# A change to a kernel

A Trainium2 kernel in raw Bass. Each change is traced through the code before it is run; then its result is given, and at the end why.

## The inputs

From the reference program:

~~~python
D_MODEL = 1024
BATCH = 1
SEQ = 256
DEPTH = 2
N_EVEN = (DEPTH + 1) // 2
N_ODD = DEPTH // 2
DIFF_HEADS = 4
DIFF_QK_DIM = 64
DIFF_V_DIM = 2 * DIFF_QK_DIM
ATTN_Q_BLOCK = 128
MOBA_HEADS = 4
MOBA_HEAD_DIM = 128
MOBA_BLOCK = 256
MOBA_TOPK = 3
MOBA_Q_CHUNK = 64
DIFF_QK_W = DIFF_HEADS * 2 * DIFF_QK_DIM
DIFF_V_W = DIFF_HEADS * DIFF_V_DIM
MOBA_W = MOBA_HEADS * MOBA_HEAD_DIM
HY_IN_W = 2 * DIFF_QK_W + DIFF_V_W + 3 * MOBA_W
HY_MIX_W = DIFF_V_W + MOBA_W
GLA_HEADS = 4
GLA_K_W = D_MODEL // 2
GLA_V_W = D_MODEL
GLA_DK = GLA_K_W // GLA_HEADS
GLA_DV = GLA_V_W // GLA_HEADS
GLA_GATE_RANK = 16
GLA_GATE_NORM = 16.0
GLA_CHUNK = 64
GLA_IN_W = 2 * GLA_K_W + 2 * GLA_V_W + GLA_GATE_RANK
D_FF = 4 * D_MODEL
ROPE_THETA = 10000.0
LN_EPS = 1e-5
RMS_EPS = 1e-5
DEEPNORM_ALPHA = (2 * DEPTH) ** 0.25
DEEPNORM_BETA = (8 * DEPTH) ** -0.25
N_MIXERS = 2
N_ATTN_LAYERS = (DEPTH + 1) // 2
N_POOL_LAYERS = DEPTH // 2
GRID_W = 64
EPS = 1e-6
HEAD_DIM = 64
N_KV_HEADS = 4
def setup_inputs(seed=0):
    out = dict(first_inputs(seed))
    for name, value in second_inputs(seed + 1).items():
        if name != "x":
            out[name + "_2"] = value
    return out
def setup_inputs(seed=0):
    import zlib
    import numpy as np
    out = dict(_drawn_inputs(seed))
    spreads = {}
    factors = {'diff_subln': 8.0,
     'gla_b_gate': 8.0,
     'gla_norm': 8.0,
     'attn_norm_2': 3.687,
     'attn_q_gain_2': 8.0,
     'attn_k_gain_2': 7.687,
     'xattn_norm_2': 7.551,
     'mem_norm_2': 5.282,
     'ffn_conv_b_2': 2.941}
    for name, (base, spread) in spreads.items():
        noise = np.random.default_rng([zlib.crc32(name.encode()), seed]).standard_normal(out[name].shape)
        drawn = base * np.exp(spread * noise) if base else spread * noise
        out[name] = jnp.asarray(drawn.astype(out[name].dtype))
    for name, factor in factors.items():
        out[name] = (out[name] * factor).astype(out[name].dtype)
    return out
~~~

## The kernel

This version passes the check below. Parts that the changes do not touch are left out, as marked.

~~~python
from contextlib import ExitStack
import numpy as np
import concourse.bass as bass
from concourse import mybir
from concourse.alu_op_type import AluOpType as ALU
ACT = mybir.ActivationFunctionType
AX = mybir.AxisListType.X
F32 = mybir.dt.float32
F32R = mybir.dt.float32r
BF16 = mybir.dt.bfloat16
U8 = mybir.dt.uint8
P = 128
# ... lines 13 to 121 left out
def build(nc, d):
    st, S = plan()
    out = d["out"]
    with ExitStack() as ctx:
# ... lines 126 to 218 left out
        def halves(b):
            return [pall[:, b:b + 2, k * T:(k + 1) * T] for k in range(2)]
        def tr_bank(t, half, base=0, pairs=None):
# ... lines 222 to 266 left out
        blk_odd = sem("blk_odd")
# ... lines 268 to 345 left out
        HY_PAIRS = []
        for t in range(TT):
            HY_PAIRS += [("diff", t, h) for h in range(4)] + [("moba", t, j) for j in range(2)]
        QK_PAIRS = [("gqa", t, j) for t in range(TT) for j in range(4)]
        XA_PAIRS = [("x", t, j) for j in range(2) for t in range(TT)]
        Q_HY, Q_QK = 0, len(HY_PAIRS)
# ... lines 352 to 555 left out
        def _(act):
# ... lines 557 to 586 left out
            def copy_low(stage, j, dst, bank, scale=1.0):
                act.wait_ge(slab_used, stage.s0 + j + 1)
                nc.scalar.activation(dst, halves(bank)[1], ACT.Copy, scale=scale).then_inc(q_low, 1)
# ... lines 590 to 592 left out
            def splits(stage, a, b):
                for j in range(a, b):
                    split(stage.s0 + j + LOOKAHEAD)
# ... lines 596 to 605 left out
            def mem_prep(l):
                if l:
                    act.wait_ge(slab_used, st["fillF"].s0 + 2)
                for half in range(2):
                    act.wait_ge(mem_normed, 2 * l + half + 1)
                    part = slice(4 * half, 4 * half + 4)
                    nc.scalar.activation(mT[:, part, 0, :], mem[l][:, part, :], ACT.Copy).then_inc(mem_hi, 1)
# ... lines 613 to 638 left out
            def blocks(base, fills, bank=4, fs=None):
                for f in fs or range(0, len(fills), 2):
# ... lines 641 to 650 left out
                    ins.then_inc(blk_odd if f % 2 else blk_even, 1)
            def softmax(pairs, q0, beside=None, before=None):
                def copy_pT(q):
                    kind, t, j = pairs[q - q0]
                    if kind != "diff":
                        return
                    w = width(kind, t)
                    act.wait_ge(pT_ready, q + 1)
                    if q >= 2:
                        act.wait_ge(pv_done, q - 1)
                    nc.scalar.activation(ar(HY_PT, 2, CH)[:, q % 2, 0:w], ps[ring(kind) + q % 2][:, 0:w], ACT.Copy).then_inc(wT_copied, 1)
                for q, (kind, t, j) in enumerate(pairs, q0):
                    w = width(kind, t)
                    pa, pt = pbuf(kind)
                    c = cols(kind, j)
                    act.wait_ge(nb_ready, q + 1)
                    if q >= 2:
                        act.wait_ge(pT_ready, q - 1)
                    for u in range(2):
                        sc = score_bank(kind, (q - q0) % ring(kind), w)
                        ins = nc.scalar.activation(ar(pa, 2, 2, T)[:, q % 2, u, 0:w], sc[:, u, :], ACT.Exp,
                                                   bias=nb[:, t, c + u:c + u + 1], accum_out=rs[:, t, c + u:c + u + 1])
                    ins.then_inc(exp_done, 1)
                    if before:
                        before(q - q0)
                    if q > q0:
                        copy_pT(q - 1)
                    if beside:
                        beside(q - q0)
            def ffn(name, base):
# ... lines 681 to 683 left out
                def group(g, i=None):
                    up = s0 + 2 * g - 1 if g else s0
                    act.wait_ge(slab_used, at(i, TURN, up + 1))
                    nc.scalar.activation(r[:, g % 2].rearrange("p (a t) -> p a t", t=T), halves(2 * (g % 2))[1], ACT.Copy).then_inc(up_low, 1)
# ... lines 688 to 704 left out
            def conv(name, l, base, cbase):
# ... lines 706 to 717 left out
                def group(g, i=None):
# ... lines 719 to 725 left out
                    nc.scalar.activation(u[:, 0], halves(0)[1], ACT.Copy).then_inc(up_low, 1)
# ... lines 727 to 734 left out
                    nc.scalar.activation(u[:, 1], halves(2)[1], ACT.Copy).then_inc(up_low, 1)
                    mid(1, cv[:, g % 2], FT2 + 2 * g, 2 * g + 1, i)
                    split(up + 1 + LOOKAHEAD, i, 12)
                    if g == CV_GROUPS - 1:
                        act.wait_ge(tail_sq, l + 1)
                        nc.scalar.activation(hh[:, g % 2, 0, :], h[:, g % 2, 0:T], ACT.Copy).then_inc(tail_hi, 1)
                        act.wait_ge(hid_sq, base + g + 1)
                        nc.scalar.activation(hh[:, g % 2, 1, :], h[:, g % 2, T:2 * T], ACT.Copy).then_inc(hid_hi, 1)
                    else:
                        act.wait_ge(hid_sq, at(i, 4, base + g + 1))
                        nc.scalar.activation(hh[:, g % 2, :, :].rearrange("p k t -> p (k t)"), h[:, g % 2, :], ACT.Copy).then_inc(hid_hi, 1)
                    if 0 < g < CV_GROUPS - 1:
                        split(up + 2 + LOOKAHEAD, i, 12)
                group(0)
                n = (CV_GROUPS - 1) // 4
                with act.Fori(0, n) as i:
                    for g in range(1, 5):
                        group(g, i)
                for g in range(1 + 4 * n, CV_GROUPS):
                    group(g)
                splits(stage, 3 * CV_GROUPS - 2, 3 * CV_GROUPS)
            def x_hi(q):
                act.wait_ge(xt_loaded[q], 16)
                nc.scalar.activation(xh[:, 2 * q:2 * q + 2, :], x_in[:, 2 * q:2 * q + 2, :], ACT.Copy).then_inc(xh_done, 1)
            def quarter_split(q):
                part = slice(q * CH, (q + 1) * CH)
                act.wait_ge(raw_loaded[0] if q == 3 else quarter_loaded[q], 16)
                nc.scalar.activation(wh[:, 0, part], raw[:, 0, part], ACT.Copy).then_inc(wh_ready if q == 3 else quarter_hi, 1)
            def half_split(h):
                part = slice(h * SLAB // 2, (h + 1) * SLAB // 2)
                act.wait_ge(raw_loaded[1] if h else half_loaded, 16)
                nc.scalar.activation(wh[:, 1, part], raw[:, 1, part], ACT.Copy).then_inc(wh_ready if h else half_hi, 1)
            for half in range(2):
                x_hi(half)
                quarter_split(2 * half)
                quarter_split(2 * half + 1)
            for half in range(2):
                x_hi(2 + half)
                half_split(half)
            nc.scalar.dma_start(ident, d["c_table"][:, C_IDENT:C_IDENT + P]).then_inc(ident_loaded, 16)
            nc.scalar.dma_start(con[:, C_MASK:C_ROPE_D], d["c_table"][:, C_MASK:C_ROPE_D]).then_inc(con_loaded, 16)
            split(2)
            nc.scalar.dma_start(con[:, C_ROPE_D:C_ALL], d["c_table"][:, C_ROPE_D:C_ALL]).then_inc(rope_loaded, 16)
            g = st["hy_in"]
            nat = ar(A_NAT, TT, 3072)
            def copy_nat(c, ts=range(TT)):
                copy_a(g, (c, 2 * c), lambda t: nat[:, t, c * CH:(c + 1) * CH], base=4 if c == 5 else 0,
                       scale={0: SCALE["diff"], 2: SCALE["moba"]}.get(c, 1.0), ts=ts)
            for c in range(5):
                splits(g, 2 * c, 2 * c + 2)
                if c == 4:
                    act.wait_ge(mem_sent, 1)
                    nc.scalar.activation(rrow[:, :], ps[4][:, 0:T], ACT.Copy).then_inc(mem_rows, 1)
                copy_nat(c)
                if c == 3:
                    mem_gain(0, 0)
                    mem_gain(0, 1)
                if c == 2:
                    rms_stats(mem_nat, nat_loaded, lambda t: 16, junk=pall[:, 4:8, :].rearrange("p (t a) n -> p t (a n)", a=2))
            act.wait_ge(lam_sum, 1)
            nc.scalar.activation(lam[:, 0:2], lam[:, 2:4], ACT.Exp).then_inc(lam_exp, 1)
# ... lines 796 to 802 stand in the diff
                nc.scalar.activation(ar(HY_SQ, TT, CH)[:, t, :], ps[out_bank("diff", t, 0)][:, :], ACT.Square).then_inc(sq_done, 1)
            def block_heads(heads):
                act.wait_ge(moba_sums, 1)
                act.wait_ge(pv_done, Q_HY + 6)
                for h in heads:
                    ins = nc.scalar.activation(xn[:, 0, CH + h * P:CH + (h + 1) * P], ps[out_bank("moba", 0, 0)][:, h * P:(h + 1) * P], ACT.Copy,
                                               scale=rr[:, 0, 8 + h:9 + h])
                if h == 3:
                    ins.then_inc(moba_free, 1)
            def beside_hy(k):
                if k == 6:
# ... lines 814 to 820 stand in the diff
            prep("hy_out", ts=(1,))
            splits(st["hy_out"], 1, 4)
            splits(st["fillA"], 0, 1)
            prep("ffn0")
            fill_out("A")
            ffn("ffn0", 0)
            ln_squares(0)
            prep("gla", ts=(0,))
            splits(st["ffn0"], 2 * SQ_GROUPS - 1, 2 * SQ_GROUPS)
            prep("gla", ts=(1,))
            fill_out("B")
            splits(st["fillB"], 0, 1)
            g = st["gla"]
            splits(g, 0, 1)
            act.wait_ge(slab_used, g.s0 + 1)
            for r in (0, 64):
                ins = nc.scalar.activation(hlow[r:r + 32, :], bank2(2)[r:r + 32, 1, :], ACT.Copy)
            ins.then_inc(bank_free, 1)
            def qk_copy(j):
                splits(g, 1 + j, 2 + j)
                copy_low(g, 1 + j, qk[:, 2 * j:2 * j + 2, :], 2 * (j % 2), P ** -0.5 if j < 2 else 1.0)
            qk_copy(0)
            for t in range(TT):
                act.wait_ge(z_ready, t + 1)
                step(nc.scalar.activation(gTmp[:, t, :], ps[4 + t][:, :], ACT.Abs))
                step(nc.scalar.activation(gTmp[:, t, :], gTmp[:, t, :], ACT.Exp, scale=-1.0))
                nc.scalar.activation(gTmp[:, t, :], gTmp[:, t, :], ACT.Ln, bias=1.0).then_inc(ln_done, 1)
            for j in (1, 2):
                qk_copy(j)
            act.wait_ge(kv_stored, 16 * 2)
            for t in range(TT):
                act.wait_ge(b_ready, t + 1)
                nc.scalar.activation(ar(GL_B, 4, T)[:, :, t * P:(t + 1) * P], bank4(6 + t), ACT.Copy).then_inc(b_copied, 1)
            qk_copy(3)
            def exps(lv):
                act.wait_ge(d_ready, lv)
                E = gE[:, lv % 2]
                if lv <= len(LEVELS):
                    nc.scalar.activation(E, E, ACT.Exp).then_inc(e_ready, 1)
                else:
                    nc.scalar.activation(E[:, :, 0:P], E[:, :, 0:P], ACT.Exp)
                    nc.scalar.activation(E[:, :, P:T], ar(GL_B, 4, T)[:, :, P:T], ACT.Exp).then_inc(e_ready, 1)
            exps(1)
            for k in range(8):
                splits(g, 5 + k, 6 + k)
                if k < 7:
                    exps(k + 2)
                if k % 2:
                    c = k // 2
                    copy_a(g, (c, 5 + 2 * c), lambda t: ar(A_NAT, TT, 2048)[:, t, c * CH:(c + 1) * CH])
            for t in range(TT):
                rv = ar(A_NAT, TT, 2048)[:, t, D:2 * D]
                act.wait_ge(bank_free, g.f0 + 4 + 5 + 8)
                nc.scalar.activation(rv, rv, ACT.Silu).then_inc(r_act, 1)
                if t == 0:
                    act.wait_ge(lv_ready, 17)
                    nc.scalar.activation(ar(GL_A01, 4, P), bank4(4), ACT.Copy).then_inc(a01_done, 1)
            for t in range(TT):
                act.wait_ge(go_ready, t + 1)
                for hp in range(2):
# ... lines 881 to 965 left out
            mem_prep(1)
# ... lines 967 to 970 left out
            for l in range(2):
# ... lines 972 to 977 left out
                def queries(j):
                    act.wait_ge(slab_used, g.s0 + j + 1)
                    nc.scalar.activation(q_hi[:, 2 * j:2 * j + 2, :], halves(2 * j)[0], ACT.Copy, scale=SCALE["x"]).then_inc(q_low, 1)
# ... lines 981 to 1061 left out
                    rms_stats(X, x_ready, x_at("pool"))
                    nc.scalar.activation(lam[:, 0:1], lam[:, 1:2], ACT.Exp, scale=0.0)
                    splits(g, 3, 4)
                    mem_values(0)
                    splits(g, 4, 5)
                    prep("xq1")
                    splits(g, 5, 6)
                    mem_values(1)
            rms_stats(X, x_ready, x_at("conv1"), (0,))
            act.wait_ge(last_half, 1)
            nc.scalar.activation(xn[:, 1, 0:CH], X[:, 1, 0:CH], ACT.Square, scale=D ** -0.5, accum_out=var[:, 1, 0:1])
            act.wait_ge(x_ready, x_count("conv1"))
            nc.scalar.activation(xn[:, 1, CH:D], X[:, 1, CH:D], ACT.Square, scale=D ** -0.5, accum_out=var[:, 1, 1:2]).then_inc(var_ready, 1)
        @block.vector
        def _(dve):
            order = [0]
            def step(ins):
                order[0] += 1
                ins.then_inc(dve_order, 1)
            def sync():
                dve.wait_ge(dve_order, order[0])
            def gate_low(s):
                high, whole = [v.rearrange("p (k n) -> p k n", n=T)[:, :, 0:P].rearrange("p k (a r) -> p k a r", a=2)
                               for v in (wh[:, s % RING, :], raw[:, s % LOWS, :])]
                nc.vector.tensor_tensor(high[:, :, :, 16:32], whole[:, :, :, 16:32], high[:, :, :, 0:16].bitcast(F32), ALU.subtract).then_inc(wl_ready, 1)
            def split(s, i=None, dstep=0):
                if s >= S:
                    return
                dve.wait_ge(wh_ready, at(i, dstep, s + 1))
                if s == st["gla"].s0:
                    gate_low(s)
                    return
                nc.vector.tensor_tensor(wl[:, s % LOWS, :], raw[:, s % LOWS, :], wh[:, s % RING, :].bitcast(F32), ALU.subtract)\
                    .then_inc(wl_ready, 1)
            def splits(stage, a, b):
                for j in range(a, b):
                    split(stage.s0 + j + LOOKAHEAD)
            def prep(name, base=0, ts=range(TT)):
                for t in ts:
                    for half in range(2):
                        dve.wait_ge(xh_done, 4 * PREPS.index(name) + 2 * t + half + 1)
                        part = slice(4 * half, 4 * half + 4), slice(t * P, (t + 1) * P)
                        dst, src, hi = xl[:, part[0], part[1]], bank4(tr_bank(t, half, base, name)), xh[:, part[0], part[1]].bitcast(F32)
                        if name == "hy_out" and half == 0:
                            nc.vector.scalar_tensor_tensor(dst, src, subln[:, 0:1], hi, ALU.mult, ALU.subtract).then_inc(bank_free, 1)
                        else:
                            nc.vector.tensor_tensor(dst, src, hi, ALU.subtract).then_inc(bank_free, 1)
            def add_low(k, dst, bank, scale=1.0):
                dve.wait_ge(q_low, k + 1)
                nc.vector.scalar_tensor_tensor(dst, halves(bank)[0], scale, dst, ALU.mult, ALU.add).then_inc(bank_free, 1)
            def gain(name):
                if name == "attn_norm":
                    dve.wait_ge(at_gain_loaded, 16)
                    return at_gain
                k = GK[name]
                dve.wait_ge(gain_loaded[k % 2], 16 * (k // 2 + 1))
                return gains[:, k % 2, :]
            def mem_apply(l):
                dve.wait_ge(mem_rows, 1)
                for half in range(2):
# ... lines 1122 to 1129 stand in the diff
            def ln_part(c, t, wait_ct, base=0):
                cs = slice(c * CH, (c + 1) * CH)
                wait_ct(c, t)
                step(nc.vector.scalar_tensor_tensor(X[:, t, cs], X[:, t, cs], ALPHA, ps[base + 2 * c + t][:, :], ALU.mult, ALU.add))
                sync()
                step(nc.vector.bn_stats(bst[:, t, c, :], X[:, t, cs]))
                if c == 1:
                    sync()
                    nc.vector.bn_aggr(mv[:, t, :], bst[:, t, :, :].rearrange("p c s -> p (c s)")).then_inc(var_ready, 1)
            def ln_center(kind, l, t):
                gg = gain(f"ln_{kind}_g{l}")
                dve.wait_ge(var_ready, norm_count(f"ln_{kind}{l}", t))
                step(nc.vector.scalar_tensor_tensor(X[:, t, :], X[:, t, :], mv[:, t, 0:1], gg, ALU.subtract, ALU.mult))
            def ln_scale(kind, l, t):
                bb = gain(f"ln_{kind}_b{l}")
                sync()
                dve.wait_ge(rstd_ready, norm_count(f"ln_{kind}{l}", t))
                nc.vector.scalar_tensor_tensor(X[:, t, :], X[:, t, :], rstd[:, t, 0:1], bb, ALU.mult, ALU.add).then_inc(x_ready, 1)
            def ln_mix(l, stage):
                w = wait_a(stage)
                if l == 0:
                    dve.wait_ge(x_loaded[0], 16)
                    dve.wait_ge(x_loaded[1], 16)
                ln_part(0, 0, w), ln_part(1, 0, w)
                ln_center("mix", l, 0), ln_scale("mix", l, 0)
                splits(stage, 1, 2)
                ln_part(0, 1, w)
                splits(stage, 2, 3)
                ln_part(1, 1, w)
                ln_center("mix", l, 1), ln_scale("mix", l, 1)
            def ln_ffn(l, f):
                w = wait_ffn(st[f"ffn{l}"].s0 + 2 * SQ_GROUPS, f)
                gg, bb = gain(f"ln_ffn_g{l}"), gain(f"ln_ffn_b{l}")
                def summed(t, c):
                    cs = slice(c * CH, (c + 1) * CH)
                    step(nc.vector.scalar_tensor_tensor(X[:, t, cs], X[:, t, cs], ALPHA, ps[4 + 2 * c + t][:, :], ALU.mult, ALU.add,
                                                        accum_out=lnsum[:, t, c:c + 1]))
                def centred(t):
                    sync()
                    nc.vector.tensor_scalar(nmean[:, t:t + 1], lnsum[:, t, 0:1], lnsum[:, t, 1:2], -1.0 / D, ALU.add, ALU.mult)\
                        .then_inc(mean_ready, 1)
                    dve.wait_ge(mean_ready, TT * l + t + 1)
                    step(nc.vector.scalar_tensor_tensor(xn[:, t, :], X[:, t, :], nmean[:, t:t + 1], gg, ALU.add, ALU.mult))
                def scaled(t):
                    sync()
                    dve.wait_ge(rstd_ready, norm_count(f"ln_ffn{l}", t))
                    nc.vector.scalar_tensor_tensor(X[:, t, :], xn[:, t, :], rstd[:, t, 0:1], bb, ALU.mult, ALU.add).then_inc(x_ready, 1)
                for c in range(2):
                    w(c, 0)
                    summed(0, c)
                centred(0)
                dve.wait_ge(ff_half, l + 1)
                summed(1, 0)
                scaled(0)
                w(1, 1)
                summed(1, 1)
                centred(1)
                scaled(1)
            def wait_a(stage):
                def w(c, t):
# ... lines 1190 to 1210 left out
                wait_ct(c, t)
                ins = nc.vector.tensor_tensor(X[:, t, cs], ps[base + 2 * c + t][:, :], X[:, t, cs], ALU.add)
                if c == 1:
                    ins.then_inc(x_ready, 1)
            def residual_rms(stage, name, gain_name):
                w = wait_a(stage) if stage is st["wo"] else wait_x(stage)
                residual(0, 0, w), residual(1, 0, w)
                if stage is st["wo"]:
                    splits(stage, 1, 2)
                rms_apply(name, gain_name, ts=(0,))
                if stage is not st["wo"]:
                    splits(stage, 1, 2)
                residual(0, 1, w)
                residual(1, 1, w)
                splits(stage, 2, 3)
                rms_apply(name, gain_name, ts=(1,))
            def rms_apply(name, gain_name, src=X, dst=xn, done=xn_ready, ts=range(TT)):
                gg = gain(gain_name)
                for t in ts:
                    dve.wait_ge(rstd_ready, norm_count(name, t))
                    nc.vector.scalar_tensor_tensor(dst[:, t, :], src[:, t, :], rstd[:, t, 0:1], gg, ALU.mult, ALU.mult).then_inc(done, 1)
            def blocks(base, fills, bank=4, fs=None):
                for f in fs or range(1, len(fills), 2):
                    kind, n = fills[f]
                    dve.wait_ge(blk_T, base + f + 1)
                    if kind:
                        for a in range(2):
                            kp = key_pairs(kind, n + a)
                            for u in range(2):
                                hs = slice(64 * u, 64 * u + 64)
                                ins = nc.vector.tensor_copy(kp[hs, u, :], bank2(bank + f % 4)[hs, a, :])
                    else:
                        ins = nc.vector.tensor_copy(qk[:, n:n + 2, :], bank2(bank + f % 4))
                    ins.then_inc(blk_odd, 1)
            def softmax(pairs, q0, after, first=None):
                def post(q):
                    kind, t, j = pairs[q - q0]
                    w = width(kind, t)
                    if kind == "diff":
                        c = cols(kind, j)
                        p = ar(pbuf(kind)[0], 2, 2, T)[:, q % 2]
                        dve.wait_ge(exp_done, q + 1)
                        step(nc.vector.reciprocal(rr[:, t, c + 1:c + 2], rs[:, t, c + 1:c + 2]))
                        sync()
                        step(nc.vector.scalar_tensor_tensor(rr[:, t, c:c + 1], rs[:, t, c:c + 1], rr[:, t, c + 1:c + 2], lam[:, 2:3],
                                                            ALU.mult, ALU.mult))
                        sync()
                        nc.vector.scalar_tensor_tensor(p[:, 0, 0:w], p[:, 1, 0:w], rr[:, t, c:c + 1], p[:, 0, 0:w],
                                                       ALU.mult, ALU.add).then_inc(diff_w, 1)
                    else:
                        dve.wait_ge(pT_ready, q + 1)
                        if q >= 2:
                            dve.wait_ge(pv_done, q - 1)
                        nc.vector.tensor_copy(ar(pbuf(kind)[1], 2, CH)[:, q % 2, 0:2 * w], ps[ring(kind) + q % 2][:, 0:2 * w]).then_inc(pT_copied, 1)
                for q, (kind, t, j) in enumerate(pairs, q0):
                    w = width(kind, t)
                    c = cols(kind, j)
                    if q == q0 + 2:
                        post(q - 1)
# ... lines 1270 to 1276 stand in the diff
                    if q >= q0 + 3:
                        after(q - q0 - 3)
                post(q0 + len(pairs) - 1)
                for k in range(len(pairs) - 3, len(pairs)):
                    after(k)
            def heads_out(dst, src, col, n, w, t):
                return nc.vector.tensor_tensor(dst.rearrange("p (h w) -> p h w", w=w), src.rearrange("p (h w) -> p h w", w=w),
                                               rr[:, t, col:col + n].unsqueeze(2).to_broadcast([P, n, w]), ALU.mult)
            def rope(x, tmp, g, half, cos, sin):
                xg = x.rearrange("p (g a h) -> p g a h", a=2, h=half)
                tg = tmp.rearrange("p (g a h) -> p g a h", a=2, h=half)
                for a in range(2):
                    tab = sin[:, a * half:(a + 1) * half].unsqueeze(1).to_broadcast([P, g, half])
                    step(nc.vector.tensor_tensor(tg[:, :, a, :], xg[:, :, 1 - a, :], tab, ALU.mult))
                sync()
                xw = x.rearrange("p (g w) -> p g w", w=2 * half)
                step(nc.vector.tensor_tensor(xw, xw, cos.unsqueeze(1).to_broadcast([P, g, 2 * half]), ALU.mult))
                sync()
                return nc.vector.tensor_tensor(x, x, tmp, ALU.add)
            def ffn(name, base, lbase):
                stage = st[name]
                s0 = stage.s0
                r, h = ar(SQ_R, 2, CH), ar(SQ_H, 2, CH)
                def group(g, i=None):
                    r2 = r[:, g % 2].rearrange("p (a t) -> p a t", t=T)
                    dve.wait_ge(up_low, at(i, TURN // 2, lbase + g + 1))
                    nc.vector.tensor_tensor(r2, halves(2 * (g % 2))[0], r2, ALU.add).then_inc(bank_free, 1)
                    dve.wait_ge(bank_free, at(i, TURN // 2, stage.f0 + 4 + g + 1))
                    nc.vector.scalar_tensor_tensor(h[:, g % 2, :], r[:, g % 2, :], 0.0, r[:, g % 2, :], ALU.max, ALU.mult).then_inc(hid_sq, 1)
                    dve.wait_ge(hid_hi, at(i, TURN // 2, base + g + 1))
                    nc.vector.tensor_tensor(hl[:, g % 2, :, :].rearrange("p k t -> p (k t)"), h[:, g % 2, :],
                                            hh[:, g % 2, :, :].rearrange("p k t -> p (k t)").bitcast(F32), ALU.subtract).then_inc(hid_lo, 1)
                split(s0 + LOOKAHEAD)
                group(0)
                n = (SQ_GROUPS - 2) // (TURN // 2)
                with dve.Fori(0, n) as i:
                    for g in range(1, 1 + TURN // 2):
                        split(s0 + 2 * g - 1 + LOOKAHEAD, i, TURN)
                        split(s0 + 2 * g + LOOKAHEAD, i, TURN)
                        group(g, i)
                for g in range(1 + n * TURN // 2, SQ_GROUPS - 1):
                    splits(stage, 2 * g - 1, 2 * g + 1)
                    group(g)
                g = SQ_GROUPS - 1
                splits(stage, 2 * g - 1, 2 * g)
                group(g)
                splits(stage, 2 * g, 2 * g + 1)
            def conv(name, l, base, cbase, lbase):
                stage = st[name]
                s0 = stage.s0
                cg, cv, sg, h = ar(CV_G, 2, 2, T), ar(CV_V, 2, 2, T), ar(CV_S, 2, CH), ar(CV_H, 2, CH)
                u = ar(CV_U, 2, 2, T)
                def sums(part, e, i):
                    dve.wait_ge(up_low, at(i, 8, lbase + e + 1))
                    nc.vector.tensor_tensor(u[:, part], halves(2 * part)[0], u[:, part], ALU.add).then_inc(bank_free, 1)
                def taps(part, dst, ft, e, i):
                    dve.wait_ge(conv_mid, at(i, 8, cbase + e + 1))
                    for a in range(2):
                        ins = nc.vector.scalar_tensor_tensor(dst[:, a, 1:T], u[:, part, a, 0:T - 1], cw[:, l, 0, bass.ds(at(i, 8, ft + a), 1)],
# ... lines 1336 to 1402 left out
                for g in range(1 + 4 * n, CV_GROUPS - 1):
                    group(g)
                last_group()
                splits(stage, 3 * CV_GROUPS - 2, 3 * CV_GROUPS - 1)
            def x_lo(q):
                dve.wait_ge(xh_done, q + 1)
                nc.vector.tensor_tensor(xl[:, 2 * q:2 * q + 2, :], x_in[:, 2 * q:2 * q + 2, :], xh[:, 2 * q:2 * q + 2, :].bitcast(F32),
                                        ALU.subtract).then_inc(bank_free, 1)
            def quarter_split(q):
                part = slice(q * CH, (q + 1) * CH)
                dve.wait_ge(wh_ready if q == 3 else quarter_hi, 1 if q == 3 else q + 1)
                nc.vector.tensor_tensor(wl[:, 0, part], raw[:, 0, part], wh[:, 0, part].bitcast(F32), ALU.subtract)\
                    .then_inc(wl_ready if q == 3 else quarter_lo, 1)
            def half_split(h):
                part = slice(h * SLAB // 2, (h + 1) * SLAB // 2)
                dve.wait_ge(wh_ready if h else half_hi, 2 if h else 1)
                nc.vector.tensor_tensor(wl[:, 1, part], raw[:, 1, part], wh[:, 1, part].bitcast(F32), ALU.subtract).then_inc(wl_ready if h else half_lo, 1)
            for half in range(2):
                x_lo(half)
                quarter_split(2 * half)
                quarter_split(2 * half + 1)
            for half in range(2):
                x_lo(2 + half)
                half_split(half)
            split(2)
            g = st["hy_in"]
            nat = ar(A_NAT, TT, 3072)
            splits(g, 0, 4)
            dve.wait_ge(small_loaded, 16 * 7)
            pairs4 = lam_in[:, :, :].rearrange("p (a b) w -> p a b w", b=2)
            step(nc.vector.tensor_tensor(pairs4[:, :, 0, :], pairs4[:, :, 0, :], pairs4[:, :, 1, :], ALU.mult))
            sync()
            nc.vector.tensor_reduce(lam[:, 2:4], pairs4[:, :, 0, :], AX, ALU.add).then_inc(lam_sum, 1)
            dve.wait_ge(con_loaded, 16)
            nc.vector.tensor_copy(maskbf, cmask).then_inc(maskbf_ready, 1)
            nc.vector.tensor_copy(identbf, ident).then_inc(maskbf_ready, 1)
            dve.wait_ge(rope_loaded, 16)
            for k in range(2):
                gk = qkg[:, k, :]
                step(nc.vector.tensor_tensor(ropeg[:, 2 * k, :, :], rope_x[0], gk.unsqueeze(1).to_broadcast([P, TT, 64]), ALU.mult))
                for a in range(2):
                    def half(v, b):
                        return v.rearrange("p t (x b h) -> p (t x) b h", b=2, h=16)[:, :, b, :]
                    gs = gk.rearrange("p (x b h) -> p x b h", b=2, h=16)[:, :, 1 - a, :]
                    for t in range(TT):
                        so = ropeg[:, 2 * k + 1, t, :].rearrange("p (x b h) -> p x b h", b=2, h=16)[:, :, a, :]
                        si = rope_x[1][:, t, :].rearrange("p (x b h) -> p x b h", b=2, h=16)[:, :, a, :]
                        step(nc.vector.tensor_tensor(so, si, gs, ALU.mult))
            nc.vector.tensor_scalar(subln[:, :], subln[:, :], (1.0 - LAMBDA_INIT) * P ** 0.5, None, ALU.mult).then_inc(subln_scaled, 1)
            dve.wait_ge(subln_scaled, 1)
            splits(g, 4, 6)
            dve.wait_ge(bank_free, g.f0 + 4 + 4)
            for t in range(TT):
                rope(nat[:, t, 0:1024], xn[:, 0, :], 16, 32, rope_d[0][:, t, :], rope_d[1][:, t, :]).then_inc(rope_done, 1)
                dve.wait_ge(rope_done, t + 1)
            splits(g, 6, 8)
            dve.wait_ge(bank_free, g.f0 + 4 + 8)
            for t in range(TT):
                rope(nat[:, t, 1024:2048], xn[:, 0, :], 8, 64, rope_m[0][:, t, :], rope_m[1][:, t, :]).then_inc(rope_done, 1)
                dve.wait_ge(rope_done, 2 + t + 1)
# ... lines 1463 to 1470 stand in the diff
            sync()
            step(nc.vector.tensor_scalar(lam[:, 2:3], lam[:, 2:3], LAMBDA_INIT, None, ALU.subtract))
            def moba_out():
                dve.wait_ge(pv_done, Q_HY + 12)
                step(nc.vector.reciprocal(rr[:, 1, 8:12], rs[:, 1, 8:12]))
                sync()
                heads_out(xn[:, 1, CH:D], ps[out_bank("moba", 1, 0)][:, :], 8, 4, P, 1)
            def diff_sums(t):
                dve.wait_ge(sq_done, t + 1)
                nc.vector.tensor_reduce(var[:, t, 0:4], ar(HY_SQ, TT, CH)[:, t, :].rearrange("p (h w) -> p h w", w=P), AX, ALU.add)\
                    .then_inc(var_ready, 1)
            def diff_out(t):
                dve.wait_ge(rstd_ready, norm_count("hy_heads", t))
# ... lines 1484 to 1489 stand in the diff
                    dve.wait_ge(exp_done, Q_HY + 6)
# ... lines 1491 to 1497 stand in the diff
            diff_out(1)
            splits(st["hy_out"], 0, 1)
            prep("hy_out", ts=(1,))
            ln_mix(0, st["hy_out"])
            prep("ffn0")
            splits(st["hy_out"], 3, 4)
            splits(st["fillA"], 0, 1)
            ffn("ffn0", 0, 0)
            ln_ffn(0, 0)
            prep("gla")
            splits(st["ffn0"], 2 * SQ_GROUPS - 1, 2 * SQ_GROUPS)
            splits(st["fillB"], 0, 1)
            g = st["gla"]
            splits(g, 0, 2)
            def qk_sum(j):
                add_low(j, qk[:, 2 * j:2 * j + 2, :], 2 * (j % 2), P ** -0.5 if j < 2 else 1.0)
            qk_sum(0)
            gg = ar(GL_G, TT, CH)
            for t in range(TT):
                dve.wait_ge(ln_done, t + 1)
                nc.vector.scalar_tensor_tensor(gg[:, t, :], ps[4 + t][:, :], 0.0, gTmp[:, t, :], ALU.min, ALU.subtract).then_inc(g_ready, 1)
            for j in range(1, 4):
                splits(g, 1 + j, 2 + j)
                qk_sum(j)
            dve.wait_ge(bank_free, g.f0 + 9)
            att = ar(GL_ATT, TT, 4, P)
            dve.wait_ge(pool_init, 3)
            def decayed(lv):
                s = (LEVELS + [P])[lv - 1]
                z2, e2 = two(ar(GL_Z, 2, 4, T)[:, lv % 2], s), two(gE[:, lv % 2], s)
                q2, k2 = two(qk[:, 0:4, :], s), two(qk[:, 4:8, :], s)
                dve.wait_ge(e_ready, lv)
                if lv >= 3:
                    dve.wait_ge(lv_ready, 2 * (lv - 2) + 2)
                nc.vector.tensor_tensor(z2[:, :, 0, :], k2[:, :, 0, :], e2[:, :, 0, :], ALU.mult)
                nc.vector.tensor_tensor(z2[:, :, 1, :], q2[:, :, 1, :], e2[:, :, 1, :], ALU.mult).then_inc(zlev_ready, 1)
            def place(lv):
                m = lvmask[:, lv * P:(lv + 1) * P].unsqueeze(1).to_broadcast([P, 4, P])
                for t in range(TT):
                    dve.wait_ge(lv_ready, 2 * lv + t + 1)
                    if lv:
                        dve.wait_ge(lv_done, 2 * (lv - 1) + t + 1)
                    nc.vector.copy_predicated(att[:, t, :, :], m, bank4(4 + 2 * (lv % 2) + t)).then_inc(lv_done, 1)
            for k in range(8):
                splits(g, 5 + k, 6 + k)
                if k:
                    place(k - 1)
                decayed(k + 1)
            place(7)
            for t in range(TT):
                rv = ar(A_NAT, TT, 2048)[:, t, D:2 * D].rearrange("p (h w) -> p h w", w=T)
                dve.wait_ge(r_act, t + 1)
                nc.vector.tensor_tensor(rv, rv, glag[:, :].unsqueeze(1).to_broadcast([P, 4, T]), ALU.mult).then_inc(sr_done, 1)
            def gla_sums(t):
                dve.wait_ge(sq_done, TT + t + 1)
                nc.vector.tensor_reduce(var[:, t, 0:4], xn[:, t, :].rearrange("p (h w) -> p h w", w=T), AX, ALU.add).then_inc(var_ready, 1)
            gla_sums(0)
            for t in range(TT):
                dve.wait_ge(rstd_ready, norm_count("gla_heads", t))
                for hp in range(2):
# ... lines 1558 to 1680 left out
            mem_prep(1)
            residual_rms(st["wo"], "xattn0", "xattn_norm0")
            for l in range(2):
# ... lines 1684 to 1687 left out
                def queries(j):
                    high, rest = q_hi[:, 2 * j:2 * j + 2, :].bitcast(F32), qk[:, 8 + 2 * j:10 + 2 * j, :]
                    dve.wait_ge(q_low, 4 + 4 * l + j + 1)
                    step(nc.vector.scalar_tensor_tensor(rest, halves(2 * j)[0], SCALE["x"], high, ALU.mult, ALU.subtract))
                    sync()
                    nc.vector.scalar_tensor_tensor(q_lo[:, 2 * j:2 * j + 2, :], halves(2 * j)[1], SCALE["x"], rest, ALU.mult, ALU.add)\
# ... lines 1694 to 1797 left out
        def _(pe):
# ... lines 1799 to 1882 left out
            def project_out(stage, src, w, v, between=None, first=True):
                if first:
# ... lines 1885 to 2149 left out
            def blocks_done(base, fills):
                pe.wait_ge(blk_even, (base + 1) // 2 + (len(fills) + 1) // 2)
                pe.wait_ge(blk_odd, (base + 1) // 2 + len(fills) // 2)
            def blocks(base, fills, src, w, v, warm=0, warm_at=0, bank=4, fs=None):
                ea = (base + 1) // 2
                fs = fs or range(len(fills))
                for f in fs:
# ... lines 2157 to 2159 left out
                    if f >= 4:
                        pe.wait_ge(blk_even if f % 2 == 0 else blk_odd, ea + (f - 4) // 2 + 1)
# ... lines 2162 to 2243 left out
            def attention(pairs, q0, v, scored=0, transposed=0, before_last=None):
                n = ring(pairs[0][0])
                for k in range(scored, n - 1):
                    scores(q0 + k, k, *pairs[k])
                for k, pair in enumerate(pairs):
                    a = k + n - 1
                    if scored <= a < len(pairs):
                        scores(q0 + a, a % n, *pairs[a])
                    if before_last and k == len(pairs) - 1:
                        before_last()
                    if k >= transposed:
                        probs_T(q0 + k, *pair)
                    if k:
                        values(q0 + k - 1, *pairs[k - 1], v)
                values(q0 + len(pairs) - 1, *pairs[-1], v)
# ... lines 2259 to 2279 left out
            def first_scores(half):
                if half == 0:
                    hy_blocks(range(4, 8))
                    pe.wait_ge(bank_free, st["hy_in"].f0 + 4 + 10)
                    for k in range(3):
                        if k == 2:
                            pe.wait_ge(blk_even, 3)
                        scores(Q_HY + k, k, *HY_PAIRS[k])
            def first_probs_T():
                for k in range(2):
                    probs_T(Q_HY + k, *HY_PAIRS[k])
# ... lines 2291 to 2297 left out
            attention(HY_PAIRS, Q_HY, nat, scored=3, transposed=2, before_last=first_tile)
            project_out(st["hy_out"], xn, xn_ready, xn_at("hy_heads"), first=False)
# ... lines 2300 to 2365 left out
            project_out(st["gla_out"], xn, xn_ready, xn_at("gla_heads"), first=False)
# ... lines 2367 to 2385 left out
            def first_quad():
                pe.wait_ge(blk_even, 4 + 2)
                pe.wait_ge(blk_odd, 4 + 1)
# ... lines 2389 to 2397 left out
            pe.wait_ge(blk_odd, 4 + 2)
# ... lines 2399 to 2424 left out
            project_out(st["wo"], None, None, None, last_pairs, first=False)
# ... lines 2426 to 2652 left out
~~~

## The check

Each version is built for the chip and then run in the instruction-level simulator with its race detector on. The run must end, and the outputs must be finite and agree with the reference within bounds. A version can fail by a data race, a semaphore race, a deadlock, NaN or inf, wrong values, a read of memory that it has not written, or a refusal by the build. The simulator fills memory that was never written with NaN and refuses most reads of bytes that still belong to an earlier tile.

## Change 1, to the kernel above

~~~diff
--- before.py
+++ after.py
@@ -796,7 +796,6 @@
             blocks(0, HY_FILLS, 2, range(4))
             splits(g, 10, 11)
             mem_prep(0)
-            splits(g, 11, 12)
             blocks(0, HY_FILLS, 2, (4, 6))
             def diff_squares(t):
                 act.wait_ge(pv_done, Q_HY + 6 * t + 4)
@@ -814,7 +813,12 @@
                     diff_squares(0)
                 if k in (8, 9):
                     block_heads((2 * k - 16, 2 * k - 15))
-            softmax(HY_PAIRS, Q_HY, beside_hy, lambda k: copy_nat(5, (k // 2,)) if k in (1, 3) else None)
+            def ahead_hy(k):
+                if k == 1:
+                    splits(g, 11, 12)
+                if k in (1, 3):
+                    copy_nat(5, (k // 2,))
+            softmax(HY_PAIRS, Q_HY, beside_hy, ahead_hy)
             prep("hy_out", ts=(0,))
             diff_squares(1)
             splits(st["hy_out"], 0, 1)
@@ -1122,8 +1126,8 @@
                     dve.wait_ge(mem_gained, 2 * l + half + 1)
                     v = mem[l][:, 4 * half:4 * half + 4, :]
                     nc.vector.tensor_tensor(v, v, rrow[:, :].unsqueeze(1).to_broadcast([P, 4, T]), ALU.mult).then_inc(mem_normed, 1)
-            def mem_prep(l):
-                for half in range(2):
+            def mem_prep(l, halves=range(2)):
+                for half in halves:
                     dve.wait_ge(mem_hi, 2 * l + half + 1)
                     part = slice(4 * half, 4 * half + 4)
                     nc.vector.tensor_tensor(mT[:, part, 1, :], mem[l][:, part, :], mT[:, part, 0, :].bitcast(F32), ALU.subtract).then_inc(mem_lo, 1)
@@ -1270,7 +1274,7 @@
                     dve.wait_ge(scores_ready, q + 1)
                     sc = score_bank(kind, (q - q0) % ring(kind), w)
                     nc.vector.tensor_reduce(nb[:, t, c:c + 2], sc, AX, ALU.max, negate=True).then_inc(nb_ready, 1)
-                    if first and q == q0:
+                    if first and q == q0 + 2:
                         first()
                     if q > q0 and q != q0 + 2:
                         post(q - 1)
@@ -1463,8 +1467,6 @@
                 splits(g, 8 + t, 9 + t)
                 if t == 0:
                     mem_apply(0)
-            splits(g, 10, 11)
-            mem_prep(0)
             blocks(0, HY_FILLS, 2, (5, 7))
             dve.wait_ge(lam_exp, 1)
             step(nc.vector.tensor_tensor(lam[:, 2:3], lam[:, 1:2], lam[:, 0:1], ALU.subtract))
@@ -1484,6 +1486,8 @@
                 dst = xn[:, t, 0:CH].rearrange("p (h w) -> p h w", w=P)
                 nc.vector.tensor_tensor(dst, bank4(out_bank("diff", t, 0)), rstd[:, t, 0:4].unsqueeze(2).to_broadcast([P, 4, P]), ALU.mult).then_inc(xn_ready, 1)
             def beside_hy(k):
+                if k in (0, 2):
+                    mem_prep(0, (k // 2,))
                 if k == 4:
                     diff_sums(0)
                 if k == 5:
@@ -1491,7 +1495,7 @@
                     nc.vector.reciprocal(rr[:, 0, 8:12], rs[:, 0, 8:12]).then_inc(moba_sums, 1)
                 if k == 7:
                     diff_out(0)
-            softmax(HY_PAIRS, Q_HY, beside_hy, lambda: splits(g, 11, 12))
+            softmax(HY_PAIRS, Q_HY, beside_hy, lambda: splits(g, 10, 12))
             prep("hy_out", ts=(0,))
             diff_sums(1)
             moba_out()
~~~

### Trace

1. The hunks, in order.
 - ACT, setup: `splits(g, 11, 12)` leaves its place between `mem_prep(0)` and `blocks(0, HY_FILLS, 2, (4, 6))`.
 - ACT, softmax call: the lambda becomes `ahead_hy`. At k=1 it issues the moved split (writes a `wh` slot, increments `wh_ready`), and at k=1 and 3 it calls `copy_nat(5, ...)`.
 - DVE `mem_prep` gains a parameter `halves`. It touches `mT[..,1,:]`, `mem[l]`, `mem_hi` and `mem_lo`.
 - DVE softmax: `first()` moves from q0 to q0+2.
 - DVE setup: `splits(g, 10, 11)` and `mem_prep(0)` are removed before `blocks(0, HY_FILLS, 2, (5, 7))`.
 - DVE `beside_hy`: k=0 and k=2 call `mem_prep(0, (k // 2,))`.
 - DVE softmax call: `first` now runs `splits(g, 10, 12)`.

2. Does ACT still issue its splits in order? Write s = g.s0 + j + LOOKAHEAD. Before, j=10 came ahead of mem_prep and j=11 ahead of the blocks. Now j=10 is unmoved and j=11 sits in `before(1)`. The next ACT split is `splits(st["hy_out"], 0, 1)`, after the softmax. `wh_ready` therefore still counts slabs in ascending order, and the DVE wait `s + 1` keeps its meaning.

3. Does DVE keep its order? j=9 comes from the loop `splits(g, 8 + t, 9 + t)` at t=1. Then `first` issues j=10 and 11 together, and the next split is `splits(st["hy_out"], 0, 1)` after the softmax. Each slab is split once, so `wl_ready` counts are unchanged.

4. The first DVE trips, with q0 = `Q_HY` = 0.
 - q=0: wait `scores_ready` 1, reduce, `nb_ready` 1.
 - q=1: wait `scores_ready` 2, reduce, `nb_ready` 2, then `post(0)`, which waits `exp_done` 1.
 - q=2: `post(1)` waits `exp_done` 2, then reduce gives `nb_ready` 3, then `first()`.
 - q=3: reduce, `post(2)`, `after(0)`.
 - q=5: `after(2)`. Last: q=11 runs `after(8)`, and the tail runs 9 to 11.

5. Can `first()` hang against ACT? It waits `wh_ready` for j=10, which ACT issued before its softmax, and then for j=11, which ACT issues in `before(1)`. ACT reaches that after the Exp of q=1, whose wait is `nb_ready` 2, given by DVE at q=1. For q below 2 there is no `pT_ready` wait. `copy_pT(0)` follows `before(1)`, so ACT is not held at a transpose first. DVE's wait is met provided that the split itself can run.

6. What can hold that ACT split? The body of ACT's `split` is left out. Its printed siblings wait on loaded raw slabs, and slot reuse may wait on slab use. Could a raw load for j=11 need the `wl_ready` of j=10, now delayed? Even then DVE issues j=10 first in `first()`, needing the `wh` of j=10 already made, `exp_done` 1 and 2, and the three scores that PE issues in `first_scores` with `scores(Q_HY + k, k, ...)` for k in 0..2. The ring does not close.

7. Could the split wait for hy_in's last slab, with PE waiting on ACT before finishing it? The old place was earlier still, ahead of `blocks(..., (4, 6))`, which PE needs in `hy_blocks(range(4, 8))` and `blk_even` 3. Any PE progress that the old split could obtain is still obtainable after those blocks and two Exps. PE's `first_probs_T` for pairs 0 and 1 needs diff weights: `post(0)` and `post(1)` depend on `exp_done` 1 and 2, both incremented before `before(1)`. That closes the reverse edge.

8. Does anything need j=10's low part sooner? Prologue splits 0, 1 and 2 precede `splits(g, 0, ...)`, which fits a lookahead of three. hy_in has twelve slabs, so j=10 and 11 are hy_out's slabs 1 and 2. PE reaches those in `project_out(st["hy_out"], ...)`. DVE has passed q=2 by then. Even scores for pair 11 are issued well after, and PE's work on pairs 0 to 2 does not consume hy_out slabs in printed lines.

9. The moved `mem_prep`. k=0 gives half 0, waiting `mem_hi` 1; k=2 gives half 1, waiting `mem_hi` 2. ACT's `mem_prep(0)` gives both before its softmax and waits only `mem_normed`, incremented in DVE's `mem_apply(0)`, still in the setup loop. There is no cycle. `mem_lo` rises twice in the same order, and the writes cover parts 0:4 and 4:8 as before.

10. Does the parameter `halves` break a call? It shadows the outer function `halves(b)` inside `mem_prep` only, and that body never calls it. `mem_prep(1)` takes `range(2)` from the default. `(k // 2,)` yields (0,) and (1,). The builder sees the same `tensor_tensor` with the same operands.

11. Who reads `mT[..,1,:]` before the later write? The PE lines that wait `mem_lo` are left out. The semaphore still follows the write, so a waiting reader is delayed. A hang needs PE to take memory keys before its `probs_T` of pair 4, since `after(2)` follows `post(4)`, which waits `pT_ready` 5. The printed `attention` loop has only scores, probs_T, values and `before_last`; the fills follow hy_out on ACT and DVE alike.

12. Could `mem[0]`'s storage be rewritten during the softmax, now that DVE reads it there? The allocation is left out. Printed writers there include Exp into the pair buffers, `HY_PT`, `HY_SQ` and `nat`, all under `ar(...)` names, and `xn`, while `mem[l]` is indexed under its own name. No printed line shows an overlap. `mT` part 0 is next written by ACT in `mem_prep(1)`, behind `slab_used` of fillF.

13. New neighbours on DVE: the split and mem subtract use SBUF only, so no PSUM bank is newly shared. `mem_prep` at k=0 follows `post(2)`; it reads nothing that post writes. The Trainium skill's VectorE page warns that same-engine read after write needs a semaphore; `mem[0]` was written by `mem_apply`, and `mem_hi` arrives through ACT's wait on `mem_normed`, which closes it.

14. Other callers that pass `first` would also shift by two pairs; no printed one exists. Weighing: the riskiest access is DVE's later read of `mem[0]`, ordered after its writer by `dve.wait_ge(mem_hi, 2 * l + half + 1)`. The riskiest wait is `first()` on the j=11 `wh`, met through `nb_ready` 2. No fault was followed to an end, so the forecast is a pass.

Verdict before the run: it passes the check (chance of passing: 81 in 100).

### Result

The version failed with a semaphore race.

~~~text
SemaphoreRace: DVE (I-2934) increments semaphore 150:blk_odd from 2 to 3 and is not ordered after PE (I-5542)'s wait for it >= 2, which can be met by Activation (I-869) (incremented it to 2) and also by this update: on hardware the wait may pass after either.
~~~

## Trying a fix

The message says DVE raises `blk_odd` from 2 to 3 unordered against PE's wait for 2. Activation's `blocks(0, HY_FILLS, 2, range(4))` supplies counts 1 and 2 from fills 1 and 3. DVE's `(5, 7)` supplies 3 and 4. PE asks for 2 before fill 7: (7 - 4) // 2 + 1. Fill 5's `blk_T` wait of 6 does not prove that Activation copied fill 3, so fills 1 and 5 can meet PE's wait while fill 3's bank is unread. Before, DVE's `splits(g, 10, 11)` waited for a `wh_ready` raised after Activation's four fills; the change moved it into `first()`. The repair can order fill 5 after fill 3's increment. Waiting for `blk_odd` 2 does so directly and leaves every moved split and `mem_prep` where the change put them.

~~~diff
--- before.py
+++ after.py
@@ -1468,4 +1468,5 @@
                 if t == 0:
                     mem_apply(0)
+            dve.wait_ge(blk_odd, 2)
             blocks(0, HY_FILLS, 2, (5, 7))
             dve.wait_ge(lam_exp, 1)
~~~

Only Activation can supply the first two counts of `blk_odd`, because DVE's own come after the new wait. Both DVE increments are then ordered after those that PE counts. No ring arises: Activation's fill 3 needs PE's fill 3, and neither needs DVE's fills 5 or 7. No total changes. The remaining risk is another ordering that the moved split or `mem_prep(0)` carried, or a storage or slab wait in left-out lines; that risk is moderate. Chance of passing: 82 in 100.

The patched version passed the check.

The run confirms that the new wait clears the reported race and exposes no second fault in the check; the patched version was not run on a chip. It cures the fault: DVE's two increments now follow Activation's two. DVE's fill 5 gives up running ahead of Activation's fill 3, which the race depended on; every moved split and `mem_prep(0)` keeps its new place.

## Why change 1 failed

The deciding rule is that an increment which a `>=` wait does not count, but which could meet it in place of one that it does, must be ordered after that wait or after the increments it does count. The removed waits had given the second order, because the Trainium skill makes ScalarE's queue strict FIFO. A chip could be harmed (not run): PE could write the bank while Activation reads it, which the PSUM page calls a collision returning wrong data.

The trace in hindsight. No step visited `blk_odd`. Step 1 recorded that `splits(g, 10, 11)` and `mem_prep(0)` leave the place before `blocks(0, HY_FILLS, 2, (5, 7))`, but no later step listed what their waits had ordered for the instruction left behind. Steps 3 and 9 followed the moved work to its new place and checked only its own counters. Step 13 looked at neighbours only at the destination and concluded that "no PSUM bank is newly shared"; sharing need not be new for its order to be lost. Step 7 named `hy_blocks(range(4, 8))` but said that PE needs `blocks(..., (4, 6))` in it; by the printed formula PE's waits at f = 4 to 7 ask for 1, 1, 2 and 2, all meant for Activation's `range(4)`, and only `blk_even` 3 needs f = 4.

The printed lines were enough: two `then_inc` lines on two engines and PE's formula show a shared counter. Asking what orders DVE's first increment after Activation's last leaves only the removed waits. Step 14's "No fault was followed to an end" rested on this gap.

To carry over. When a block containing waits is moved away from in front of an instruction that increments a semaphore shared by two engines, check whether those waits were what ordered its increments after the other engine's or after the wait that does not count them, and whether any wait's value can now be reached by the wrong one.
